# A change to a kernel

A Trainium2 kernel in Tile. Each change is traced through the code before it is run; then its result is given, and at the end why.

## The inputs

From the reference program:

~~~python
D_MODEL = 1024
BATCH = 1
SEQ = 512
DEPTH = 2
GRID_W = 64
CTX_LEN = 256
N_MIXERS = 3
EPS = 1e-6
ROPE_BASE = 10000.0
Q_BLOCK = 128
N_MOD = 6
MLA_HEADS = 8
MLA_NOPE = 128
MLA_ROPE = 64
MLA_V = 128
MLA_Q_RANK = 384
MLA_KV_RANK = 256
HG_HEADS = 8
HG_DK = D_MODEL // HG_HEADS
HG_DV = D_MODEL // HG_HEADS
HG_CHUNK = 64
DF_HEADS = 8
DF_DQK = D_MODEL // (2 * DF_HEADS)
DF_DV = 2 * DF_DQK
D_FF = -(-(8 * D_MODEL) // (3 * 256)) * 256
N_MLA = (DEPTH + N_MIXERS - 1) // N_MIXERS
N_HG = (DEPTH + N_MIXERS - 2) // N_MIXERS
N_DF = DEPTH // N_MIXERS
kernel_name = 'hybrid_mla_hgrn2_diffattn_dit'
_drawn_inputs = setup_inputs
def setup_inputs(seed: int = 0) -> dict:
    key = jax.random.key(seed)
    ks = iter(jax.random.split(key, 40))
    D = D_MODEL
    def nrm(shape, scale):
        return scale * jax.random.normal(next(ks), shape, jnp.float32)
    def gain(shape):
        return 1.0 + nrm(shape, 0.02)
    return {
        'x': nrm((BATCH, SEQ, D), 1.0),
        'c': nrm((BATCH, D), 1.0),
        'ctx': nrm((BATCH, CTX_LEN, D), 1.0),
        'c_ctx': nrm((D,), 1.0),
        'ada_w': nrm((DEPTH, D, N_MOD * D), 0.5 * D ** -0.5),
        'ada_b': nrm((DEPTH, N_MOD * D), 0.02),
        'norm1_w': gain((DEPTH, D)),
        'norm2_w': gain((DEPTH, D)),
        'ffn_w1': nrm((DEPTH, D, D_FF), D ** -0.5),
        'ffn_w3': nrm((DEPTH, D, D_FF), D ** -0.5),
        'ffn_w2': nrm((DEPTH, D_FF, D), D_FF ** -0.5),
        'mla_w_in': nrm((N_MLA, D, MLA_Q_RANK + MLA_KV_RANK + MLA_ROPE), D ** -0.5),
        'mla_q_norm_w': gain((N_MLA, MLA_Q_RANK)),
        'mla_kv_norm_w': gain((N_MLA, MLA_KV_RANK)),
        'mla_w_uq': nrm((N_MLA, MLA_Q_RANK, MLA_HEADS * (MLA_NOPE + MLA_ROPE)), MLA_Q_RANK ** -0.5),
        'mla_w_ukv': nrm((N_MLA, MLA_KV_RANK, MLA_HEADS * (MLA_NOPE + MLA_V)), MLA_KV_RANK ** -0.5),
        'mla_qn_w': gain((N_MLA, MLA_NOPE)),
        'mla_qr_w': gain((N_MLA, MLA_ROPE)),
        'mla_kn_w': gain((N_MLA, MLA_NOPE)),
        'mla_kr_w': gain((N_MLA, MLA_ROPE)),
        'mla_w_o': nrm((N_MLA, MLA_HEADS * MLA_V, D), (MLA_HEADS * MLA_V) ** -0.5),
        'hg_w_in': nrm((N_HG, D, 5 * D), D ** -0.5),
        'hg_lb_logits': nrm((DEPTH, 2, D), 1.0),
        'hg_o_norm_w': gain((N_HG, HG_DV)),
        'hg_w_o': nrm((N_HG, D, D), D ** -0.5),
        'df_w_qkv': nrm((N_DF, D, 3 * D), D ** -0.5),
        'df_qn_w': gain((N_DF, DF_DQK)),
        'df_kn_w': gain((N_DF, DF_DQK)),
        'df_lambda': nrm((N_DF, 4, DF_DQK), 0.1),
        'df_sub_norm_w': gain((N_DF, DF_DV)),
        'df_w_o': nrm((N_DF, D, D), D ** -0.5),
    }
def setup_inputs(seed=0):
    import zlib
    import numpy as np
    out = dict(_drawn_inputs(seed))
    spreads = {}
    factors = {'ctx': 3.735,
     'norm1_w': 7.12,
     'norm2_w': 6.379,
     'mla_q_norm_w': 8.0,
     'mla_kv_norm_w': 8.0,
     'mla_qn_w': 8.0,
     'mla_qr_w': 8.0,
     'mla_kn_w': 8.0,
     'mla_kr_w': 8.0,
     'hg_o_norm_w': 24.232}
    for name, (base, spread) in spreads.items():
        noise = np.random.default_rng([zlib.crc32(name.encode()), seed]).standard_normal(out[name].shape)
        drawn = base * np.exp(spread * noise) if base else spread * noise
        out[name] = jnp.asarray(drawn.astype(out[name].dtype))
    for name, factor in factors.items():
        out[name] = (out[name] * factor).astype(out[name].dtype)
    return out
~~~

## The kernel

This version passes the check below. Parts that the changes do not touch are left out, as marked.

~~~python
import math
from contextlib import ExitStack
import numpy as np
import concourse.bass as bass
import concourse.tile as tile
from concourse import mybir
from concourse.masks import make_identity
F32 = mybir.dt.float32
F32R = mybir.dt.float32r
AF = mybir.ActivationFunctionType
ALU = mybir.AluOpType
AX = mybir.AxisListType
PSUM = bass.MemoryType.PSUM
P = 128
D = 1024
KD = D // P
NL = 512
NC_ = 256
NT = NL + NC_
TT = NT // P
LT = NL // P
FF = 2816
KF = FF // P
H = 8
DN = 128
DR = 64
QR = 384
KVR = 256
EPS = 1e-6
SCALE = 1.0 / math.sqrt(DN + DR)
NEXP = "natural_log_exp_and_others"
SEGS = ((0, 0, NL), (1, NL, NT))
HALF = ((0, 0, NL // 2), (0, NL // 2, NL))
VEC_N1, VEC_N2, VEC_AB, VEC_LB, VEC_ON = 0, 16, 32, 128, 160
VEC_LEN = 161
BC_Q, BC_KV, BC_QN, BC_KN, BC_QR, BC_KR = 0, 384, 640, 768, 896, 960
BC_LEN = 1024
RING = 1024
BT = 3
ADA_HEAD = ((16,), (), (20,), (), (24,), (), (28,), (32, 36, 48, 52, 56, 60))
ADA_HG = ((), (), (), (), (), (), (), (24, 28, 32, 36))
RB = BT * 320
NB3 = BT * 384
class Kernel:
    def __init__(self, tc, a, out, dbg=None):
        self.tc, self.nc, self.a, self.out = tc, tc.nc, a, out
        self.dbg = dbg or {}
        self.ahead = {}
        self.turn = 0
    def pool(self, es, name, bufs=1, space=None, side=None):
        kw = {"reuse_waits": "tile"}
        if space is not None:
            kw["space"] = space
        if side is not None:
            kw["side"] = side
        return es.enter_context(self.tc.tile_pool(name=name, bufs=bufs, **kw))
    def weight(self, name, idx, c0, c1):
        nc = self.nc
        key = (name, idx, c0, c1)
        if key in self.ahead:
            return self.ahead.pop(key)
        src, n = self.a[name][(*idx, slice(None), slice(c0, c1))], c1 - c0
        w = self.ring.tile([P, RING], F32, tag="wf", name="wf", bufs=4)
        hi = self.ring.tile([P, RING], F32R, tag="wh", name="wh", bufs=3)
        lo = self.ring.tile([P, RING], F32R, tag="wl", name="wl", bufs=3)
        nc.sync.dma_start(out=w[:, :n], in_=src)
        nc.scalar.copy(hi[:, :n], w[:, :n])
        nc.gpsimd.tensor_sub(lo[:, :n], w[:, :n], hi[:, :n].bitcast(F32))
        return hi, lo
    def fetch(self, *key):
        self.ahead[key] = self.weight(*key)
    def mm3(self, out, terms):
        nc, n = self.nc, len(terms)
        for i, ((lh, ll), (rh, rl)) in enumerate(terms):
            nc.tensor.matmul(out, lhsT=lh, rhs=rh, start=(i == 0), stop=False)
            nc.tensor.matmul(out, lhsT=lh, rhs=rl, start=False, stop=False)
            nc.tensor.matmul(out, lhsT=ll, rhs=rh, start=False, stop=(i == n - 1))
    def mm3m(self, outs):
        nc = self.nc
        n = len(outs[0][1])
        for i in range(n):
            for out, terms in outs:
                (lh, ll), (rh, rl) = terms[i]
                nc.tensor.matmul(out, lhsT=lh, rhs=rh, start=(i == 0), stop=False)
                nc.tensor.matmul(out, lhsT=lh, rhs=rl, start=False, stop=False)
                nc.tensor.matmul(out, lhsT=ll, rhs=rh, start=False, stop=(i == n - 1))
    def build(self):
        nc, a = self.nc, self.a
        with ExitStack() as es:
            self.const = self.pool(es, "const")
            self.ring = self.pool(es, "ring")
            self.setup()
            self.layer0()
    def setup(self):
        nc, a, const = self.nc, self.a, self.const
        ident = const.tile([P, P], F32, name="ident")
        make_identity(nc, ident)
        self.ident = ident
        ones = const.tile([P, P], F32, name="ones")
        nc.vector.memset(ones, 1.0)
        self.ones = ones
        eps = const.tile([P, 1], F32, name="eps")
        nc.vector.memset(eps, EPS)
        self.eps = eps
        vec = const.tile([P, VEC_LEN], F32, name="vec")
        nc.sync.dma_start(out=vec, in_=a["VEC"])
        self.vec = vec
        cc = const.tile([P, KD, 2], F32, name="cc")
        nc.sync.dma_start(out=cc, in_=a["CC"])
        s32 = const.tile([P, KD, 32], F32, name="s32")
        nc.vector.memset(s32, 0.0)
        nc.scalar.activation(s32[:, :, 0:2], cc, AF.Silu)
        self.s32 = s32
        self.lower_bounds()
        self.mod = [const.tile([P, 48, 2], F32, name=f"mod{l}") for l in range(2)]
        self.nsc = {}
    def ada(self, l, u0, n, pool, ps, tag="ada", bufs=1):
        nc = self.nc
        rows_ps = ps.tile([P, 512], F32, tag=tag, name="rows_ps", bufs=bufs)
        for i in range(n):
            w = self.ring.tile([P, RING], F32, tag="wf", name="adaw", bufs=4)
            nc.sync.dma_start(out=w[:, :D], in_=self.a["ADA"][l, u0 + i])
            for k in range(KD):
                j = k % 4
                nc.tensor.matmul(rows_ps[32 * j:32 * j + 32, i * P:(i + 1) * P], lhsT=self.s32[:, k, :],
                                 rhs=w[:, k * P:(k + 1) * P], start=(k < 4), stop=(k >= 4))
        rows = pool.tile([P, 512], F32, tag="adarow", name="rows", bufs=1)
        nc.scalar.copy(rows[:, :n * P], rows_ps[:, :n * P])
        tp = ps.tile([P, 512], F32, tag=tag, name="ada_t", bufs=bufs)
        for i in range(n):
            nc.tensor.transpose(tp[:, i * P:(i + 1) * P], rows[:, i * P:(i + 1) * P], self.ident)
        s = pool.tile([P, 4, 2], F32, tag="adas", name="adas", bufs=2)
        nc.vector.tensor_reduce(s[:, :n], tp[:, :n * P].rearrange("p (u j c) -> p u c j", u=n, j=4)[:, :, 0:2, :], axis=AX.X, op=ALU.add)
        b = self.vec[:, VEC_AB + l * 48 + u0:VEC_AB + l * 48 + u0 + n]
        nc.vector.tensor_tensor(self.mod[l][:, u0:u0 + n, :], s[:, :n], b.unsqueeze(2).broadcast_to([P, n, 2]), op=ALU.add)
    def norm_scale(self, l, which):
        nc = self.nc
        m0 = 8 if which == 0 else 32
        t = self.const.tile([P, KD, 2], F32, name=f"nsc{l}{which}")
        v0 = (VEC_N1 if which == 0 else VEC_N2) + l * KD
        w = self.vec[:, v0:v0 + KD].unsqueeze(2).broadcast_to([P, KD, 2])
        nc.vector.scalar_tensor_tensor(t, self.mod[l][:, m0:m0 + KD, :], 1.0, w, op0=ALU.add, op1=ALU.mult)
        self.nsc[(l, which)] = t
    def sq_add(self, pool, acc, xk, s, k, c0, c1):
        nc = self.nc
        n = c1 - c0
        if k == 0:
            nc.scalar.activation(acc[:, c0:c1], xk, AF.Square)
            return
        sq = pool.tile([P, NL], F32, tag=f"sq{s}", name="sq", bufs=1)
        nc.scalar.activation(sq[:, :n], xk, AF.Square)
        eng = nc.vector if k == KD - 1 else nc.gpsimd
        eng.tensor_add(acc[:, c0:c1], acc[:, c0:c1], sq[:, :n])
    def norm_rb(self, acc, segs, pool, rb, nt):
        nc = self.nc
        rbs = []
        for i, (s, c0, c1) in enumerate(segs):
            n = c1 - c0
            t4 = n // P
            tp = nt()
            for t in range(t4):
                nc.tensor.transpose(tp[:, t * P:(t + 1) * P], acc[:, c0 + t * P:c0 + (t + 1) * P], self.ident)
            r = pool.tile([P, 3, LT], F32, tag=f"nr{i}", name="nr", bufs=1)
            nc.vector.tensor_reduce(r[:, 0, :t4], tp[:, :n].rearrange("p (t f) -> p t f", f=P), axis=AX.X, op=ALU.add)
            self.sqrt_ins = nc.scalar.activation(r[:, 1, :t4], r[:, 0, :t4], AF.Sqrt, scale=1.0 / D, bias=self.eps)
            nc.vector.reciprocal(r[:, 2, :t4], r[:, 1, :t4])
            dg = pool.tile([P, LT, P], F32, tag="dg", name="dg", bufs=1)
            nc.vector.tensor_tensor(dg[:, :t4], self.ident.unsqueeze(1).broadcast_to([P, t4, P]),
                                    r[:, 2, :t4].unsqueeze(2).broadcast_to([P, t4, P]), op=ALU.mult)
            o = rb(i, c0, c1)
            nc.tensor.matmul(o, lhsT=self.ones, rhs=dg[:, :t4].rearrange("p t f -> p (t f)"), start=True, stop=True)
            rbs.append(o)
        return rbs
    def norm(self, l, which, x, rbs, segs, pool, a_hi, a_lo):
        nc = self.nc
        sc = self.nsc[(l, which)]
        sh0 = 0 if which == 0 else 24
        for k in range(KD):
            t = pool.tile([P, NT], F32, tag="nx", name="nx", bufs=2)
            for (s, c0, c1), rb in zip(segs, rbs):
                sh = self.mod[l][:, sh0 + k, s:s + 1]
                nc.vector.scalar_tensor_tensor(t[:, c0:c1], x[s][:, k, c0 - SEGS[s][1]:c1 - SEGS[s][1]], sc[:, k, s:s + 1], rb,
                                               op0=ALU.mult, op1=ALU.mult)
                nc.scalar.activation(a_hi[:, k, c0:c1], t[:, c0:c1], AF.Identity, bias=sh)
                nc.vector.scalar_tensor_tensor(a_lo[:, k, c0:c1], t[:, c0:c1], sh, a_hi[:, k, c0:c1].bitcast(F32),
                                               op0=ALU.add, op1=ALU.subtract)
    def rsqrt(self, out, v, pool, tag):
        nc = self.nc
        sh = [P, v.shape[-1]]
        lg = pool.tile(sh, F32, tag=tag + "l", name="lg", bufs=2)
        nc.scalar.activation(lg, v, AF.Ln, bias=self.eps)
        y = pool.tile(sh, F32, tag=tag + "y", name="y", bufs=2)
        nc.scalar.activation(y, lg, AF.Exp, scale=-0.5)
        h = pool.tile(sh, F32, tag=tag + "h", name="h", bufs=2)
        nc.vector.tensor_scalar(h, v, -0.5, -0.5 * EPS, op0=ALU.mult, op1=ALU.add)
        w = pool.tile(sh, F32, tag=tag + "w", name="w", bufs=2)
        nc.vector.tensor_mul(w, h, y)
        w2 = pool.tile(sh, F32, tag=tag + "x", name="w2", bufs=2)
        nc.vector.tensor_mul(w2, w, y)
        nc.vector.scalar_tensor_tensor(out, w2, 1.5, y, op0=ALU.add, op1=ALU.mult)
    def rope(self, out, m, tab, pool):
        nc = self.nc
        n = m.shape[1]
        r1 = pool.tile([P, n, DR], F32, tag="rp1", name="rp1", bufs=1)
        nc.gpsimd.tensor_mul(r1, m, tab[:, :, 0, :])
        r2 = pool.tile([P, n, DR], F32, tag="rp2", name="rp2", bufs=1)
        v = [x.rearrange("p t (a b c) -> p t a b c", a=2, b=2) for x in (r2, m, tab[:, :, 1, :])]
        for b in range(2):
            nc.gpsimd.tensor_mul(v[0][:, :, :, b, :], v[1][:, :, :, 1 - b, :], v[2][:, :, :, b, :])
        nc.gpsimd.tensor_add(out.rearrange("p t (a c) -> p t a c", a=2), r1.unsqueeze(2).broadcast_to([P, n, 2, DR]),
                             r2.unsqueeze(2).broadcast_to([P, n, 2, DR]))
    def dump(self, name, ap):
        if name in self.dbg:
            self.nc.sync.dma_start(out=self.dbg[name], in_=ap)
    def dumpx(self, name, x):
        if name in self.dbg:
            for s, c0, c1 in SEGS:
                self.nc.sync.dma_start(out=self.dbg[name][:, :, c0:c1], in_=x[s])
    def layer0(self):
        nc, a, tc = self.nc, self.a, self.tc
        es_act = ExitStack()
        self.act = self.pool(es_act, "act")
        with ExitStack() as mla:
            a_hi = self.act.tile([P, KD, NT], F32R, tag="a_hi", name="a_hi")
            a_lo = self.act.tile([P, KD, NT], F32R, tag="a_lo", name="a_lo")
            with ExitStack() as es:
                self.mla_in(es, mla, a_hi, a_lo)
            oT = self.act.tile([P, H, NT], F32, tag="a_hi", name="oT")
# ... lines 229 to 231 left out
        if "stopo" in self.dbg:
            es_act.close()
            return
        with ExitStack() as es0:
            xp = self.pool(es0, "xp", side="right")
            self.p3 = self.pool(es0, "p3", space=PSUM)
            esc = es0.enter_context(ExitStack())
            xcp = self.pool(esc, "xcp", side="right")
            x = [xp.tile([P, KD, NL], F32, name="xl"), xcp.tile([P, KD, NC_], F32, name="xc")]
            for k in range(KD):
                for s, c0, c1 in SEGS:
                    nc.sync.dma_start(out=x[s][:, k, :], in_=a["XT"][:, k, c0:c1])
            with ExitStack() as es:
                ps = self.pool(es, "psm", space=PSUM)
                spool = self.pool(es, "n1s", side="right")
                acc = spool.tile([P, NT], F32, name="acc")
                with ExitStack() as es2:
                    self.mla_out(es2, oT, x, ps, spool, acc)
                es_act.close()
                self.dumpx("xm0", x)
                acc1 = spool.tile([P, NT], F32, name="acc1")
                with ExitStack() as es2:
                    self.ffn(es2, 0, x, SEGS, acc, ps, spool, acc1)
                self.dumpx("xf0", x)
                es_act = es0.enter_context(ExitStack())
                self.act = self.pool(es_act, "act1")
                f_hi = self.act.tile([P, KD, NT], F32R, tag="a_hi", name="f_hi")
                f_lo = self.act.tile([P, KD, NT], F32R, tag="a_lo", name="f_lo")
                self.norm_scale(1, 0)
                with ExitStack() as es2:
                    npool = self.pool(es2, "n1")
                    rbs = self.norm_rb(acc1, SEGS, npool, lambda i, c0, c1: self.bank(ps)[:, :c1 - c0], lambda: self.bank(ps))
                    self.norm(1, 0, x, rbs, SEGS, npool, f_hi, f_lo)
                    for m in (1, 2):
                        self.fetch("HW", (m, 0), 0, 1024)
                    for u in range(16, 24, 4):
                        self.ada(1, u, 4, npool, self.p3, "L", bufs=3)
            self.dump("a1", f_hi.bitcast(F32))
            esc.close()
            with ExitStack() as es:
                self.layer1(es, x, f_hi, f_lo, es_act)
    def mla_in(self, es, mla, a_hi, a_lo):
        nc, a = self.nc, self.a
        st = self.pool(es, "st", side="right")
        bc = st.tile([P, BC_LEN], F32, name="bc")
        rt = st.tile([P, TT, 2, DR], F32, name="rt")
        ktab = st.tile([P, TT, 2, DR], F32, name="ktab")
        w_hi = st.tile([P, KD, 704], F32R, name="w_hi")
        w_lo = st.tile([P, KD, 704], F32R, name="w_lo")
        ps = self.pool(es, "ps_in", bufs=3, space=PSUM)
        with ExitStack() as es1:
            ap = self.pool(es1, "adap")
            x = [ap.tile([P, KD, c1 - c0], F32, name=f"x0{s}") for s, c0, c1 in SEGS]
            for k in range(KD):
                for s, c0, c1 in SEGS:
                    nc.sync.dma_start(out=x[s][:, k, :], in_=a["XT"][:, k, c0:c1])
            for u in range(0, 16, 4):
                self.ada(0, u, 4, ap, ps, "pa", 3)
            acc = ap.tile([P, NT], F32, name="acc")
            for k in range(KD):
                for s, c0, c1 in SEGS:
                    self.sq_add(ap, acc, x[s][:, k, :], s, k, c0, c1)
            self.norm_scale(0, 0)
            rb = ps.tile([P, NT], F32, tag="tp", name="rb", bufs=1)
            rbs = self.norm_rb(acc, SEGS, ap, lambda i, c0, c1: rb[:, c0:c1], lambda: ps.tile([P, NL], F32, tag="pb", name="nt", bufs=3))
            self.norm(0, 0, x, rbs, SEGS, ap, a_hi, a_lo)
        self.dump("a_hi", a_hi.bitcast(F32))
        for k in range(KD):
            w = self.ring.tile([P, RING], F32, tag="wf", name="wf", bufs=4)
            nc.sync.dma_start(out=w[:, :704], in_=a["WIN"][:, k, :])
            nc.scalar.copy(w_hi[:, k, :], w[:, :704])
            nc.gpsimd.tensor_sub(w_lo[:, k, :], w[:, :704], w_hi[:, k, :].bitcast(F32))
        nc.sync.dma_start(out=bc, in_=a["BC"].partition_broadcast(P))
        nc.sync.dma_start(out=rt, in_=a["ROPE"])
        cn = self.pool(mla, "cn")
        cn_hi = cn.tile([P, 5, NT], F32R, name="cn_hi")
        cn_lo = cn.tile([P, 5, NT], F32R, name="cn_lo")
        kr_hh = cn.tile([P, NT], F32R, name="kr_hh")
        kr_lo = cn.tile([P, NT], F32R, name="kr_lo")
        wqk = cn.tile([P, DN], F32, name="wqk")
        qtab = cn.tile([P, TT, 2, DR], F32, name="qtab")
# ... lines 313 to 325 left out
        def proj(ts):
            pab = [(ps.tile([P, QR], F32, tag="pa", name="pa"), ps.tile([P, 320], F32, tag="pb", name="pb")) for _ in ts]
            self.mm3m([(pab[i][j], [((a_hi[:, k, t * P:(t + 1) * P], a_lo[:, k, t * P:(t + 1) * P]),
                                     (w_hi[:, k, c0:c1], w_lo[:, k, c0:c1])) for k in range(KD)])
                       for i, t in enumerate(ts) for j, (c0, c1) in enumerate(((0, QR), (QR, 704)))])
            return pab
        pabs = proj(range(3))
        for t in range(TT):
# ... lines 334 to 337 left out
            ss = tmp.tile([P, 3], F32, tag="ss", name="ss")
            junk = tmp.tile([P, QR], F32, tag="junk", name="junk")
            for i, (src, n) in enumerate(((pa, QR), (pb[:, 0:KVR], KVR), (pb[:, KVR:320], DR))):
                nc.scalar.activation(junk[:, :n], src, AF.Square, scale=1.0 / math.sqrt(n), accum_out=ss[:, i:i + 1])
            r = tmp.tile([P, 3], F32, tag="r", name="r")
            self.rsqrt(r, ss, tmp, "in")
            c = tmp.tile([P, 6, P], F32, tag="c", name="c")
# ... lines 345 to 347 left out
            m = tmp.tile([P, 1, DR], F32, tag="m", name="m")
            nc.vector.tensor_scalar(m[:, 0, :], pb[:, KVR:320], r[:, 2:3], None, op0=ALU.mult)
            self.rope(c[:, 5:6, :], m, ktab[:, t:t + 1], tmp)
            tp = ps.tile([P, 6, P], F32, tag="tp", name="tp", bufs=1)
# ... lines 352 to 359 left out
    def mla_attend(self, es, oT):
# ... lines 361 to 364 left out
        ps = self.pool(es, "ps_at", bufs=1, space=PSUM)
        arena = self.act.tile([P, 4 * RB + 2 * NB3], F32, tag="a_lo", name="arena")
        raws = arena[:, :4 * RB].rearrange("p (i t c) -> p i t c", i=4, t=BT)
        for h in range(H):
# ... lines 369 to 376 left out
            qk_hi = hp.tile([P, 3, NT], F32R, tag="qk_hi", name="qk_hi")
            qk_lo = hp.tile([P, 2, NT], F32R, tag="qk_lo", name="qk_lo")
            v_hi = hp.tile([P, TT, DN], F32R, tag="v_hi", name="v_hi", bufs=3)
            v_lo = hp.tile([P, TT, DN], F32R, tag="v_lo", name="v_lo", bufs=3)
            for t0 in range(0, TT, BT):
# ... lines 382 to 384 left out
                for t in range(t0, t0 + BT):
                    ts = slice(t * P, (t + 1) * P)
                    if even:
                        pq = ps.tile([P, 512], F32, tag="pq", name="pq", bufs=2)
                        self.mm3(pq[:, 0:384], [((cn_hi[:, k, ts], cn_lo[:, k, ts]), wq[k]) for k in range(3)])
                        nc.scalar.copy(raws[:, i % 4:i % 4 + 3:2, t - t0, 0:192], pq[:, 0:384].rearrange("p (s c) -> p s c", s=2))
                    pk = ps.tile([P, 512], F32, tag="pq", name="pk", bufs=2)
# ... lines 392 to 395 left out
                sq = tmp.tile([P, BT, 5, 64], F32, tag="sq", name="sq", bufs=1)
                nc.scalar.activation(sq.rearrange("p t g c -> p t (g c)"), raw, AF.Square, scale=1.0 / math.sqrt(DN))
                g5 = tmp.tile([P, BT, 5], F32, tag="g5", name="g5")
                nc.vector.tensor_reduce(g5, sq, axis=AX.X, op=ALU.add)
                ss = tmp.tile([P, BT, 3], F32, tag="ss", name="ss")
                nc.vector.tensor_tensor(ss[:, :, 0:3:2], g5[:, :, 0:4:3], g5[:, :, 1:5:3], op=ALU.add)
                nc.vector.tensor_scalar(ss[:, :, 1:2], g5[:, :, 2:3], 2.0, None, op0=ALU.mult)
                r = tmp.tile([P, BT, 3], F32, tag="r", name="r")
# ... lines 404 to 408 left out
                m = tmp.tile([P, BT, DR], F32, tag="m", name="m", bufs=1)
                nc.vector.tensor_tensor(m, raw[:, :, 128:192], r[:, :, 1:2].broadcast_to([P, BT, DR]), op=ALU.mult)
                self.rope(n3[:, :, 2, :], m, qtab[:, t0:t0 + BT], tmp)
                for t in range(t0, t0 + BT):
                    ts = slice(t * P, (t + 1) * P)
                    tp = ps.tile([P, 3, P], F32, tag="tp", name="tp")
# ... lines 415 to 419 left out
            for q0, nq, k0, k1 in ((0, 2, 0, TT), (2, 2, 0, TT), (4, 2, 4, TT)):
                nk = k1 - k0
                pt_hi = tmp.tile([P, TT, 256], F32R, tag="pt_hi", name="pt_hi", bufs=1)
                pt_lo = tmp.tile([P, TT, 256], F32R, tag="pt_lo", name="pt_lo", bufs=1)
                for qi in range(nq):
                    qs = slice((q0 + qi) * P, (q0 + qi + 1) * P)
                    sc = ps.tile([P, NT], F32, tag="sc", name="sc")
# ... lines 427 to 438 left out
                    nm = tmp.tile([P, 1], F32, tag="nm", name="nm")
                    nc.vector.tensor_reduce(nm, sc[:, ks], axis=AX.X, op=ALU.max, negate=True)
                    p = tmp.tile([P, NT], F32, tag="p", name="p")
                    rsum = tmp.tile([P, 1], F32, tag="rsum", name="rsum")
                    nc.scalar.activation(p[:, ks], sc[:, ks], AF.Exp, bias=nm, accum_out=rsum)
                    rinv = tmp.tile([P, 1], F32, tag="rinv", name="rinv")
                    nc.vector.reciprocal(rinv, rsum)
                    nc.vector.tensor_scalar(p[:, ks], p[:, ks], rinv, None, op0=ALU.mult)
                    tp2 = ps.tile([P, TT, P], F32, tag="tp2", name="tp2")
                    for j in range(k0, k1):
                        nc.tensor.transpose(tp2[:, j, :], p[:, j * P:(j + 1) * P], self.ident)
                    js, qq = slice(k0, k1), slice(qi * P, (qi + 1) * P)
                    nc.scalar.copy(pt_hi[:, js, qq], tp2[:, js, :])
                    nc.vector.tensor_sub(pt_lo[:, js, qq], tp2[:, js, :], pt_hi[:, js, qq].bitcast(F32))
                ov = ps.tile([P, 256], F32, tag="ov", name="ov")
                self.mm3(ov, [((v_hi[:, j, :], v_lo[:, j, :]), (pt_hi[:, j, :], pt_lo[:, j, :])) for j in range(k0, k1)])
                nc.scalar.copy(oT[:, h, q0 * P:q0 * P + 256], ov)
            if h == H - 1:
                for n in range(2):
                    self.fetch("MWO", (n,), 0, 1024)
            for u in ADA_HEAD[h]:
                self.ada(u // 48, u % 48, 4, tmp, ps, "pq", bufs=2)
    def residual(self, x, k, pos, gate, segs, pool=None, acc=None):
        nc = self.nc
        for po, (s, c0, c1) in zip(pos, segs):
            xk = x[s][:, k, c0 - SEGS[s][1]:c1 - SEGS[s][1]]
            nc.vector.scalar_tensor_tensor(xk, po, gate[:, s:s + 1], xk, op0=ALU.mult, op1=ALU.add)
            if acc is not None:
                self.sq_add(pool, acc, xk, s, k, c0, c1)
    def po(self, ps, n):
        if n == NL:
            return self.p3.tile([P, n], F32, tag="L", name="po", bufs=3)
        return self.bank(ps)[:, :n]
    def bank(self, ps):
        return ps.tile([P, 512], F32, tag="q", name="q", bufs=5)
    def proj_out(self, ps, terms, segs):
        r = []
        for s, c0, c1 in segs:
            po = self.po(ps, c1 - c0)
            self.mm3(po, [(w, (h[..., c0:c1], l[..., c0:c1])) for w, (h, l) in terms])
            r.append(po)
        return r
    def split_heads(self, oT, n, o_hi, o_lo):
        nc = self.nc
        for h in range(H):
            nc.scalar.copy(o_hi[:, h, :], oT[:, h, :])
            nc.vector.tensor_sub(o_lo[:, h, :], oT[:, h, :], o_hi[:, h, :].bitcast(F32))
    def mla_out(self, es, oT, x, ps, spool, acc):
        nc, a = self.nc, self.a
        op = self.pool(es, "op")
        o_hi = op.tile([P, H, NT], F32R, name="o_hi")
        o_lo = op.tile([P, H, NT], F32R, name="o_lo")
        self.split_heads(oT, NT, o_hi, o_lo)
        for n in range(KD):
            wh, wl = self.weight("MWO", (n,), 0, 1024)
            po = self.proj_out(ps, [((wh[:, k * P:(k + 1) * P], wl[:, k * P:(k + 1) * P]), (o_hi[:, k, :], o_lo[:, k, :]))
                                    for k in range(H)], SEGS)
            self.residual(x, n, po, self.mod[0][:, 16 + n, :], SEGS, spool, acc)
    def strassen_weights(self, raw, w, fs):
        nc = self.nc
        r0, r1 = raw
        b = lambda t, i: t[:, i * w:(i + 1) * w]
        sa = fs.tile([P, RING], F32, tag="ws", name="sa", bufs=2)
        nc.vector.tensor_add(b(sa, 1), b(r1, 0), b(r1, 1))
        nc.vector.tensor_sub(b(sa, 0), b(sa, 1), b(r0, 0))
        sb = fs.tile([P, RING], F32, tag="ws", name="sb", bufs=2)
        nc.vector.tensor_sub(b(sb, 0), b(r0, 0), b(r1, 0))
        nc.vector.tensor_sub(b(sb, 1), b(r0, 1), b(sa, 0))
        for src, c0, c1 in ((r0, 0, 2), (sa, 0, 2), (sb, 0, 2), (r1, 1, 2)):
            n = (c1 - c0) * w
            hi = self.ring.tile([P, RING], F32R, tag="wh", name="sh", bufs=3)
            lo = self.ring.tile([P, RING], F32R, tag="wl", name="sl", bufs=3)
            s = src[:, c0 * w:c1 * w]
            nc.scalar.copy(hi[:, :n], s)
            nc.gpsimd.tensor_sub(lo[:, :n], s, hi[:, :n].bitcast(F32))
            for i in range(c1 - c0):
                yield b(hi, i), b(lo, i)
    def strassen_tokens(self, op, y, T, hn):
        nc = self.nc
        b = lambda i, j: y[:, i, j * hn:(j + 1) * hn]
        nc.gpsimd.tensor_sub(T[:, 0, :], b(0, 1), b(0, 0))
        nc.gpsimd.tensor_sub(T[:, 1, :], b(1, 1), b(0, 1))
        nc.gpsimd.tensor_sub(T[:, 2, :], b(1, 1), T[:, 0, :])
        nc.gpsimd.tensor_sub(T[:, 3, :], b(1, 0), T[:, 2, :])
        for i0, i1, src in ((0, 1, b(0, 0)), (1, 3, y[:, 1, :]), (3, 7, T.rearrange("p a b -> p (a b)"))):
            hi, lo = (op[:, j, i0:i1, :].rearrange("p a b -> p (a b)") for j in range(2))
            nc.scalar.copy(hi, src)
            nc.vector.tensor_sub(lo, src, hi.bitcast(F32))
    def ffn(self, es, l, x, segs, acc, ps, spool=None, acc1=None):
        nc, a = self.nc, self.a
        n = segs[-1][2]
        hn = n // 2
        KP = KD // 2
        dram = self.pool(es, "gd", space=bass.MemoryType.DRAM)
        gd = [dram.tile([P, 2, n], F32, name=f"gd{p}") for p in range(KF // 2)]
        self.norm_scale(l, 1)
        with ExitStack() as es2:
            fs = self.pool(es2, "fs")
            fop = self.pool(es2, "fop")
            ops = [fop.tile([P, 2, 7, hn], F32R, name=f"op{j}") for j in range(KP)]
            st = lambda: fs.tile([P, 4, hn], F32, tag="s", name="s", bufs=4)
            rbs = self.norm_rb(acc, segs, fs, lambda i, c0, c1: self.bank(ps)[:, :c1 - c0], lambda: self.bank(ps))
            sc = self.nsc[(l, 1)]
            for j in range(KP):
                y = st().rearrange("p a b -> p (a b)").rearrange("p (a b) -> p a b", a=2)
                for i, k in enumerate((j, j + KP)):
                    t = fs.tile([P, n], F32, tag="nx", name="nx", bufs=1)
                    for (s, c0, c1), rb in zip(segs, rbs):
                        nc.vector.scalar_tensor_tensor(t[:, c0:c1], x[s][:, k, c0 - SEGS[s][1]:c1 - SEGS[s][1]], sc[:, k, s:s + 1], rb,
                                                       op0=ALU.mult, op1=ALU.mult)
                        nc.scalar.activation(y[:, i, c0:c1], t[:, c0:c1], AF.Identity, bias=self.mod[l][:, 24 + k, s:s + 1])
                self.strassen_tokens(ops[j], y, st(), hn)
            for u in range(40, 48, 4):
                self.ada(l, u, 4, fs, ps, "q", 5)
            for p in range(KF // 2):
                self.ffn_up(l, p, hn, ops, fs, ps, gd[p], st)
        with ExitStack() as es2:
            self.ffn_down(es2, l, x, segs, n, gd, ps, spool, acc1)
    def ffn_up(self, l, p, hn, ops, fs, ps, gd, st):
        nc = self.nc
        cs = []
        for m in ("W1", "W3"):
            raw = []
            for i in range(2):
                w = self.ring.tile([P, RING], F32, tag="wf", name="wf", bufs=4)
                nc.sync.dma_start(out=w, in_=self.a[m][l, 2 * p + i])
                raw.append(w)
            c = st()
            ws = self.strassen_weights(raw, 512, fs)
            def prod(t):
                wh, wl = next(ws)
                self.turn = (self.turn + 3) % 8
                o = (self.bank(ps) if self.turn < 5 else self.p3.tile([P, 512], F32, tag="L", name="o", bufs=3))[:, :hn]
                self.mm3(o, [((wh[:, k * P:(k + 1) * P], wl[:, k * P:(k + 1) * P]), (op[:, 0, t, :], op[:, 1, t, :]))
                             for k, op in enumerate(ops)])
                return o
            add = nc.vector.tensor_add
            nc.scalar.copy(c[:, 3, :], prod(0))
            add(c[:, 0, :], c[:, 3, :], prod(1))
            add(c[:, 1, :], c[:, 3, :], prod(5))
            p5 = prod(3)
            add(c[:, 2, :], c[:, 1, :], prod(4))
            add(c[:, 3, :], c[:, 2, :], p5)
            add(c[:, 1, :], c[:, 1, :], p5)
            add(c[:, 1, :], c[:, 1, :], prod(2))
            add(c[:, 2, :], c[:, 2, :], prod(6))
            cs.append(c.rearrange("p a b -> p (a b)"))
        s, g = cs
        nc.scalar.activation(s, s, AF.Silu)
        nc.vector.tensor_mul(g, g, s)
        nc.sync.dma_start(out=gd, in_=g.rearrange("p (a b) -> p a b", a=2))
    def ffn_down(self, es, l, x, segs, n, gd, ps, spool, acc):
        nc = self.nc
        gp = self.pool(es, "gp")
        chunks = ((0, 6), (6, 11)) if l == 0 else ((0, 11),)
        for p0, p1 in chunks:
            terms_g = []
            for p in range(p0, p1):
                g = gp.tile([P, 2, n], F32, tag="g", name="g", bufs=2)
                nc.sync.dma_start(out=g, in_=gd[p])
                gs = gp.tile([P, 2, 2, n], F32R, tag="gs", name="gs", bufs=8 if l == 0 else 11)
                nc.scalar.copy(gs[:, 0], g)
                nc.vector.tensor_sub(gs[:, 1], g, gs[:, 0].bitcast(F32))
                terms_g += [(gs[:, 0, i, :], gs[:, 1, i, :]) for i in range(2)]
            last = p1 == KF // 2
            k0, k1 = 2 * p0, 2 * p1
            step = -(-(k1 - k0) // (-(-(k1 - k0) // 8)))
            for c in range(KD):
                terms = []
                for k in range(k0, k1, step):
                    m = min(step, k1 - k)
                    wh, wl = self.weight("W2", (l, c), k * P, (k + m) * P)
                    terms += [((wh[:, i * P:(i + 1) * P], wl[:, i * P:(i + 1) * P]), terms_g[k - k0 + i]) for i in range(m)]
                po = self.proj_out(ps, terms, segs)
                self.residual(x, c, po, self.mod[l][:, 40 + c, :], segs, spool if last else None, acc if last else None)
                if last and l == 1:
                    nc.sync.dma_start(out=self.out[:, c, :], in_=x[0][:, c, :])
    def lower_bounds(self):
        nc, c = self.nc, self.const
        l0, l1 = self.vec[:, VEC_LB:VEC_LB + 16], self.vec[:, VEC_LB + 16:VEC_LB + 32]
        mx = c.tile([P, 16], F32, name="lbm")
        nc.vector.tensor_tensor(mx, l0, l1, op=ALU.max)
        e = c.tile([P, 2, 16], F32, name="lbe")
# ... lines 622 to 624 left out
        sm = c.tile([P, 16], F32, name="lbs")
        nc.vector.tensor_add(sm, e[:, 0, :], e[:, 1, :])
        nc.vector.reciprocal(sm, sm)
        self.p0 = c.tile([P, 16], F32, name="p0")
        self.p1 = c.tile([P, 16], F32, name="p1")
        nc.vector.tensor_mul(self.p0, e[:, 0, :], sm)
        nc.vector.tensor_mul(self.p1, e[:, 1, :], sm)
    def layer1(self, es, x, f_hi, f_lo, es_act):
        nc, a = self.nc, self.a
        with ExitStack() as es1:
            spool = self.pool(es1, "n3s", side="right")
            acc = spool.tile([P, NL], F32, name="acc")
            es2 = es1.enter_context(ExitStack())
            oT = self.pool(es2, "oT1", side="right").tile([P, H, NL], F32, name="o1T")
            with ExitStack() as es3:
# ... lines 640 to 642 left out
            o_hi = self.act.tile([P, H, NL], F32R, tag="a_hi", name="o_hi")
            o_lo = self.act.tile([P, H, NL], F32R, tag="a_lo", name="o_lo")
            self.split_heads(oT, NL, o_hi, o_lo)
            segs = SEGS[:1]
            for n in range(KD):
                wh, wl = self.weight("HWO", (n,), 0, 1024)
                sg = segs if n < KD - 1 else HALF
                po = self.proj_out(ps, [((wh[:, k * P:(k + 1) * P], wl[:, k * P:(k + 1) * P]), (o_hi[:, k, :], o_lo[:, k, :]))
                                        for k in range(H)], sg)
                self.residual(x, n, po, self.mod[1][:, 16 + n, :], sg, spool, acc)
            es2.close()
            es_act.close()
            with ExitStack() as es2:
                self.ffn(es2, 1, x, HALF, acc, ps)
    def hgrn(self, es, a_hi, a_lo, oT):
        nc, a = self.nc, self.a
# ... lines 659 to 661 left out
        ps = self.pool(es, "ps_h", space=PSUM)
        msk = hc.tile([P, 6, 32], F32, name="msk")
        nc.sync.dma_start(out=msk, in_=a["MSK"])
        zero = hc.tile([P, 1], F32, name="zero")
        nc.vector.memset(zero, 0.0)
        won = self.vec[:, VEC_ON:VEC_ON + 1]
        iv = None
        for h in range(H):
            pr = self.head_proj(h, a_hi, a_lo, hp, tmp, ps)
            if h % 2 == 0:
                iv = hp.tile([P, TT, 256], F32, tag="iv", name="iv", bufs=2)
                wi = [self.weight("HWI", (h // 2,), s * 1024, (s + 1) * 1024) for s in range(2)]
                for t in range(TT):
                    ts = slice(t * P, (t + 1) * P)
                    pi = self.p3.tile([P, 512], F32, tag="L", name="pi", bufs=3)[:, :256]
# ... lines 677 to 685 left out
    def hproj(self, h, m, ps, a_hi, a_lo, segs, turn=False):
        wh, wl = self.weight("HW", (m, h), 0, 1024)
        r = [self.p3.tile([P, 512], F32, tag="L", name="pz", bufs=3)[:, :c1 - c0] for c0, c1 in segs]
        outs = [(p, [((wh[:, k * P:(k + 1) * P], wl[:, k * P:(k + 1) * P]), (a_hi[:, k, c0:c1], a_lo[:, k, c0:c1])) for k in range(KD)])
                for p, (c0, c1) in zip(r, segs)]
        if turn:
            self.mm3m(outs)
        else:
            for p, terms in outs:
                self.mm3(p, terms)
        return r
    def head_proj(self, h, a_hi, a_lo, hp, tmp, ps):
        nc = self.nc
        X = hp.tile([P, 4, NL], F32, tag="X", name="X", bufs=2)
        F = hp.tile([P, 2, NL], F32, tag="F", name="F", bufs=2)
        Fc = tmp.tile([P, 2, NC_], F32, tag="Fc", name="Fc")
        Kc = tmp.tile([P, 2, NC_], F32, tag="Kc", name="Kc")
        for d, xs in ((1, 1), (0, 2)):
# ... lines 704 to 706 left out
            for z, n, f, k in ((zs[0], NL, F[:, d, :], X[:, xs, :]), (zs[1], NC_, Fc[:, d, :], Kc[:, d, :])):
                sf = tmp.tile([P, NL], F32, tag="sf", name="sf", bufs=3)
                nc.scalar.activation(sf[:, :n], z, AF.Sigmoid)
                nc.vector.tensor_scalar(f, sf[:, :n], p0, p1, op0=ALU.mult, op1=ALU.add)
                sn = tmp.tile([P, NL], F32, tag="sf", name="sn", bufs=3)
# ... lines 712 to 714 left out
        q = tmp.tile([P, NL], F32, tag="q", name="q")
# ... lines 716 to 718 left out
        k0 = tmp.tile([P, NL], F32, tag="k0", name="k0")
        nc.gpsimd.tensor_add(k0, X[:, 1, :], X[:, 2, :])
        gz, = self.hproj(h, 3, ps, a_hi, a_lo, ((0, NL),))
        sg = tmp.tile([P, NL], F32, tag="sf", name="sg", bufs=3)
        nc.scalar.activation(sg, gz, AF.Sigmoid)
        gs = hp.tile([P, NL], F32, tag="gs", name="gs", bufs=2)
        nc.vector.tensor_mul(gs, gz, sg)
        return X, F, Fc, Kc, q, k0, gs
    def head(self, h, ih, pr, oT, tmp, ps, msk, zero, won):
        nc = self.nc
        X, F, Fc, Kc, q, k0, gs = pr
        E = tmp.tile([P, 2, NC_], F32, tag="E", name="E")
# ... lines 731 to 737 left out
        so = ps.tile([P, 4, P], F32, tag="so", name="so")
# ... lines 739 to 741 left out
        S = tmp.tile([P, 2, LT, P], F32, tag="S", name="S")
        nc.scalar.copy(S[:, 1, 0, :], so[:, 1, :])
        nc.scalar.copy(S[:, 0, LT - 1, :], so[:, 0, :])
        lv = ps.tile([P, 8, LT, 32], F32, tag="lv", name="lv")
        T = F
        ps_ = X.ap[0][0]
        for l in range(6):
            L = 0 if l == 0 else 1 << (l - 1)
            if l:
                nb = NL // (2 * L)
                km = tmp.tile([P, NL], F32, tag="km", name="km", bufs=2)
# ... lines 753 to 764 left out
            if l:
                T = self.grow(X, T, L, tmp)
        at = ps.tile([P, LT, P], F32, tag="at", name="at")
        for L in (32, 64):
# ... lines 769 to 773 left out
            T = self.grow(X, T, L, tmp)
        att = tmp.tile([P, LT, P], F32, tag="att", name="att")
        lm = tmp.tile([P, 6, LT, 32], F32, tag="lm", name="lm")
        nc.vector.tensor_tensor(lm, lv[:, 0:6], msk.unsqueeze(2).broadcast_to([P, 6, LT, 32]), op=ALU.mult)
        dg = tmp.tile([P, LT, 32], F32, tag="dg", name="dg")
# ... lines 779 to 786 left out
        for d, slot, tiles in ((1, 1, (0, 1, 2)), (0, 2, (3, 2, 1))):
            kt = self.tok_major([X[:, slot, t * P:(t + 1) * P] for t in tiles], tmp, ps, "kt")
            u = ps.tile([P, 4, P], F32, tag="so", name="u")
# ... lines 790 to 794 left out
        o = ps.tile([P, LT, P], F32, tag="so", name="o")
# ... lines 796 to 800 left out
        ss = tmp.tile([P, LT], F32, tag="ss", name="ss")
        junk = tmp.tile([P, P], F32, tag="junk", name="junk")
        for t in range(LT):
            nc.scalar.activation(junk, o[:, t, :], AF.Square, scale=1.0 / math.sqrt(P), accum_out=ss[:, t:t + 1])
        rt = tmp.tile([P, LT], F32, tag="rt", name="rt")
        nc.scalar.activation(rt, ss, AF.Sqrt, bias=self.eps)
        nc.vector.reciprocal(rt, rt)
        on = tmp.tile([P, LT, P], F32, tag="att", name="on")
        nc.vector.tensor_tensor(on, o, rt.unsqueeze(2).broadcast_to([P, LT, P]), op=ALU.mult)
        tp = ps.tile([P, NL], F32, tag="tp", name="otp")
# ... lines 811 to 813 left out
    def tok_major(self, srcs, tmp, ps, tag):
        nc = self.nc
        tp = ps.tile([P, 4, P], F32, tag="tp", name="tp")
        for i, s in enumerate(srcs):
            nc.tensor.transpose(tp[:, i, :], s, self.ident)
        r = tmp.tile([P, 4, P], F32, tag=tag, name=tag)
        nc.scalar.copy(r[:, :len(srcs)], tp[:, :len(srcs)])
        return r
    def grow(self, X, T, L, tmp):
        nc = self.nc
        nb = NL // (2 * L)
        xv = X.rearrange("p s (m b r) -> p s m b r", m=nb, b=2)
        tv = T.rearrange("p s (m b) -> p s m b", b=2)
        for s, b in ((2, 1), (0, 0)):
            v = xv[:, s:s + 2, :, b, :]
            t = tv[:, :, :, 1 - b].unsqueeze(3).broadcast_to([P, 2, nb, L])
            nc.vector.tensor_tensor(v, v, t, op=ALU.mult)
        n = tmp.tile([P, 2, nb], F32, tag=f"T{2 * L}", name="T")
        nc.vector.tensor_tensor(n, tv[:, :, :, 0], tv[:, :, :, 1], op=ALU.mult)
        return n
def pack(i):
    f = {k: np.asarray(v) for k, v in i.items()}
    def cols(w, n):
        k, m = w.shape
        return np.ascontiguousarray(w.reshape(k // P, P, m // n, n).transpose(2, 1, 0, 3)).reshape(m // n, P, k // P * n)
    def vec(v):
        return v.reshape(-1, P).T
# ... lines 841 to 863 left out
    d["MSK"] = np.ascontiguousarray(np.tile(np.stack(lv, 1), (4, 1, 1)).astype(np.float32))
    row = np.repeat(np.arange(NL // 64, dtype=np.float32), 64)
    col = np.tile(np.arange(64, dtype=np.float32), NL // 64)
# ... lines 867 to 870 left out
    sgn = np.tile(np.repeat(np.array([-1.0, 1.0]), 16), 2)
# ... lines 872 to 874 left out
def kernel(**inputs):
    import concourse.bacc as bacc
    from concourse.bass_utils import run_bass_kernel_spmd
    nc = bacc.Bacc("TRN2", target_bir_lowering=False, num_devices=1)
    arrays = {f"in_{n}": v for n, v in pack(inputs).items()}
    aps = {n[3:]: nc.dram_tensor(n, v.shape, mybir.dt.from_np(v.dtype), kind="ExternalInput").ap() for n, v in arrays.items()}
    out = nc.dram_tensor("out_0_dram", (P, KD, NL), F32, kind="ExternalOutput").ap()
    with tile.TileContext(nc, schedule_with_timeline_sim=True) as tc:
        Kernel(tc, aps, out).build()
    r = run_bass_kernel_spmd(nc, [arrays], core_ids=[0])
    o = np.asarray(r.results[0]["out_0_dram"])
    return np.ascontiguousarray(o.transpose(2, 1, 0)).reshape(1, NL, D)
~~~

## The check

Each version is built for the chip and then run in the instruction-level simulator with its race detector on. The run must end, and the outputs must be finite and agree with the reference within bounds. A version can fail by a data race, a semaphore race, a deadlock, NaN or inf, wrong values, a read of memory that it has not written, or a refusal by the build. The simulator fills memory that was never written with NaN and refuses most reads of bytes that still belong to an earlier tile. Tile gives a tile its slot at its first write; tiles of one tag take their slots in the order in which the code first writes them, while other ready work may be reordered; a deadlock over slots is found when the kernel is built.

## Change 1, to the kernel above

~~~diff
--- before.py
+++ after.py
@@ -39,6 +39,7 @@
 BT = 3
 ADA_HEAD = ((16,), (), (20,), (), (24,), (), (28,), (32, 36, 48, 52, 56, 60))
 ADA_HG = ((), (), (), (), (), (), (), (24, 28, 32, 36))
+KEEP, SB, GSB = (1, 6), (3, 4), (7, 5)
 RB = BT * 320
 NB3 = BT * 384
 class Kernel:
@@ -147,7 +148,7 @@
         if k == 0:
             nc.scalar.activation(acc[:, c0:c1], xk, AF.Square)
             return
-        sq = pool.tile([P, NL], F32, tag=f"sq{s}", name="sq", bufs=1)
+        sq = pool.tile([P, NL], F32, tag="sq", name="sq", bufs=1)
         nc.scalar.activation(sq[:, :n], xk, AF.Square)
         eng = nc.vector if k == KD - 1 else nc.gpsimd
         eng.tensor_add(acc[:, c0:c1], acc[:, c0:c1], sq[:, :n])
@@ -244,12 +245,12 @@
             with ExitStack() as es:
                 ps = self.pool(es, "psm", space=PSUM)
                 spool = self.pool(es, "n1s", side="right")
-                acc = spool.tile([P, NT], F32, name="acc")
+                acc = spool.tile([P, NT], F32, tag="acc", name="acc")
                 with ExitStack() as es2:
                     self.mla_out(es2, oT, x, ps, spool, acc)
                 es_act.close()
                 self.dumpx("xm0", x)
-                acc1 = spool.tile([P, NT], F32, name="acc1")
+                acc1 = spool.tile([P, NT], F32, tag="acc", name="acc1")
                 with ExitStack() as es2:
                     self.ffn(es2, 0, x, SEGS, acc, ps, spool, acc1)
                 self.dumpx("xf0", x)
@@ -513,48 +514,84 @@
             nc.gpsimd.tensor_sub(lo[:, :n], s, hi[:, :n].bitcast(F32))
             for i in range(c1 - c0):
                 yield b(hi, i), b(lo, i)
-    def strassen_tokens(self, op, y, T, hn):
-        nc = self.nc
-        b = lambda i, j: y[:, i, j * hn:(j + 1) * hn]
-        nc.gpsimd.tensor_sub(T[:, 0, :], b(0, 1), b(0, 0))
-        nc.gpsimd.tensor_sub(T[:, 1, :], b(1, 1), b(0, 1))
-        nc.gpsimd.tensor_sub(T[:, 2, :], b(1, 1), T[:, 0, :])
-        nc.gpsimd.tensor_sub(T[:, 3, :], b(1, 0), T[:, 2, :])
-        for i0, i1, src in ((0, 1, b(0, 0)), (1, 3, y[:, 1, :]), (3, 7, T.rearrange("p a b -> p (a b)"))):
-            hi, lo = (op[:, j, i0:i1, :].rearrange("p a b -> p (a b)") for j in range(2))
-            nc.scalar.copy(hi, src)
-            nc.vector.tensor_sub(lo, src, hi.bitcast(F32))
+    def split(self, hi, lo, src, eng):
+        self.nc.scalar.copy(hi, src)
+        eng.tensor_sub(lo, src, hi.bitcast(F32))
     def ffn(self, es, l, x, segs, acc, ps, spool=None, acc1=None):
         nc, a = self.nc, self.a
         n = segs[-1][2]
         hn = n // 2
         KP = KD // 2
+        keep = KEEP[l]
         dram = self.pool(es, "gd", space=bass.MemoryType.DRAM)
-        gd = [dram.tile([P, 2, n], F32, name=f"gd{p}") for p in range(KF // 2)]
+        gd = [dram.tile([P, 2, n], F32, name=f"gd{p}") for p in range(keep, KF // 2)]
+        kept = self.pool(es, "gk")
+        gk = [kept.tile([P, 2, 2, n], F32R, name=f"gk{p}") for p in range(keep)]
         self.norm_scale(l, 1)
         with ExitStack() as es2:
             fs = self.pool(es2, "fs")
             fop = self.pool(es2, "fop")
             ops = [fop.tile([P, 2, 7, hn], F32R, name=f"op{j}") for j in range(KP)]
-            st = lambda: fs.tile([P, 4, hn], F32, tag="s", name="s", bufs=4)
+            st = lambda: fs.tile([P, 4, hn], F32, tag="s", name="s", bufs=SB[l])
             rbs = self.norm_rb(acc, segs, fs, lambda i, c0, c1: self.bank(ps)[:, :c1 - c0], lambda: self.bank(ps))
             sc = self.nsc[(l, 1)]
+            T1 = fs.tile([P, KP, hn], F32, name="T1")
             for j in range(KP):
-                y = st().rearrange("p a b -> p (a b)").rearrange("p (a b) -> p a b", a=2)
+                y = st()
+                y2 = y.rearrange("p a b -> p (a b)").rearrange("p (a b) -> p a b", a=2)
                 for i, k in enumerate((j, j + KP)):
-                    t = fs.tile([P, n], F32, tag="nx", name="nx", bufs=1)
+                    t = fs.tile([P, RING], F32, tag="ws", name="nx", bufs=2)
                     for (s, c0, c1), rb in zip(segs, rbs):
                         nc.vector.scalar_tensor_tensor(t[:, c0:c1], x[s][:, k, c0 - SEGS[s][1]:c1 - SEGS[s][1]], sc[:, k, s:s + 1], rb,
                                                        op0=ALU.mult, op1=ALU.mult)
-                        nc.scalar.activation(y[:, i, c0:c1], t[:, c0:c1], AF.Identity, bias=self.mod[l][:, 24 + k, s:s + 1])
-                self.strassen_tokens(ops[j], y, st(), hn)
+                        nc.scalar.activation(y2[:, i, c0:c1], t[:, c0:c1], AF.Identity, bias=self.mod[l][:, 24 + k, s:s + 1])
+                    for b in range(2):
+                        o = ops[j][:, :, (0, 3, 1, 2)[2 * i + b], :]
+                        self.split(o[:, 0], o[:, 1], y[:, 2 * i + b, :], nc.vector)
+                T = st()[:, 0:3, :]
+                self.strassen_tokens(y, T1[:, j, :], T)
+                self.split(*(ops[j][:, q, 4:7, :].rearrange("p a b -> p (a b)") for q in range(2)), T.rearrange("p a b -> p (a b)"), nc.vector)
             for u in range(40, 48, 4):
                 self.ada(l, u, 4, fs, ps, "q", 5)
             for p in range(KF // 2):
-                self.ffn_up(l, p, hn, ops, fs, ps, gd[p], st)
+                s, g = (self.ffn_first if p == 0 else self.ffn_up)(l, p, hn, ops, fs, ps, st)
+                if p == 0:
+                    for j, op in enumerate(ops):
+                        self.split(op[:, 0, 3, :], op[:, 1, 3, :], T1[:, j, :], nc.vector)
+                s, g = (t.rearrange("p a b -> p (a b)") for t in (s, g))
+                nc.scalar.activation(s, s, AF.Silu)
+                nc.vector.tensor_mul(g, g, s)
+                if p < keep:
+                    self.split(*(gk[p][:, i].rearrange("p a b -> p (a b)") for i in range(2)), g, nc.vector)
+                else:
+                    nc.sync.dma_start(out=gd[p - keep], in_=g.rearrange("p (a b) -> p a b", a=2))
         with ExitStack() as es2:
-            self.ffn_down(es2, l, x, segs, n, gd, ps, spool, acc1)
-    def ffn_up(self, l, p, hn, ops, fs, ps, gd, st):
+            self.ffn_down(es2, l, x, segs, n, gk, gd, ps, spool, acc1)
+    def strassen_tokens(self, y, T1, T):
+        sub = self.nc.gpsimd.tensor_sub
+        sub(T1, y[:, 1, :], y[:, 0, :])
+        sub(T[:, 0, :], y[:, 3, :], y[:, 1, :])
+        sub(T[:, 1, :], y[:, 3, :], T1)
+        sub(T[:, 2, :], y[:, 2, :], T[:, 1, :])
+    def up_bank(self, ps, hn):
+        self.turn = (self.turn + 3) % 8
+        return (self.bank(ps) if self.turn < 5 else self.p3.tile([P, 512], F32, tag="L", name="o", bufs=3))[:, :hn]
+    def ffn_first(self, l, p, hn, ops, fs, ps, st):
+        nc = self.nc
+        c = [st(), st()]
+        for i in range(2):
+            outs = []
+            for m in ("W1", "W3"):
+                wh, wl = self.weight(m, (l, 2 * p + i), 0, 1024)
+                for b in range(2):
+                    terms = [((wh[:, k * P:(k + 1) * P], wl[:, k * P:(k + 1) * P]), tuple(ops[j][:, q, t, :] for q in range(2)))
+                             for j in range(len(ops)) for k, t in ((j, 3 * b), (j + len(ops), 1 + b))]
+                    outs.append((self.up_bank(ps, hn), terms))
+            self.mm3m(outs)
+            for q, (o, _) in enumerate(outs):
+                nc.scalar.copy(c[q // 2][:, 2 * i + q % 2, :], o)
+        return c
+    def ffn_up(self, l, p, hn, ops, fs, ps, st):
         nc = self.nc
         cs = []
         for m in ("W1", "W3"):
@@ -567,8 +604,7 @@
             ws = self.strassen_weights(raw, 512, fs)
             def prod(t):
                 wh, wl = next(ws)
-                self.turn = (self.turn + 3) % 8
-                o = (self.bank(ps) if self.turn < 5 else self.p3.tile([P, 512], F32, tag="L", name="o", bufs=3))[:, :hn]
+                o = self.up_bank(ps, hn)
                 self.mm3(o, [((wh[:, k * P:(k + 1) * P], wl[:, k * P:(k + 1) * P]), (op[:, 0, t, :], op[:, 1, t, :]))
                              for k, op in enumerate(ops)])
                 return o
@@ -582,23 +618,23 @@
             add(c[:, 1, :], c[:, 1, :], p5)
             add(c[:, 1, :], c[:, 1, :], prod(2))
             add(c[:, 2, :], c[:, 2, :], prod(6))
-            cs.append(c.rearrange("p a b -> p (a b)"))
-        s, g = cs
-        nc.scalar.activation(s, s, AF.Silu)
-        nc.vector.tensor_mul(g, g, s)
-        nc.sync.dma_start(out=gd, in_=g.rearrange("p (a b) -> p a b", a=2))
-    def ffn_down(self, es, l, x, segs, n, gd, ps, spool, acc):
+            cs.append(c)
+        return cs
+    def ffn_down(self, es, l, x, segs, n, gk, gd, ps, spool, acc):
         nc = self.nc
         gp = self.pool(es, "gp")
         chunks = ((0, 6), (6, 11)) if l == 0 else ((0, 11),)
+        keep = len(gk)
         for p0, p1 in chunks:
             terms_g = []
             for p in range(p0, p1):
-                g = gp.tile([P, 2, n], F32, tag="g", name="g", bufs=2)
-                nc.sync.dma_start(out=g, in_=gd[p])
-                gs = gp.tile([P, 2, 2, n], F32R, tag="gs", name="gs", bufs=8 if l == 0 else 11)
-                nc.scalar.copy(gs[:, 0], g)
-                nc.vector.tensor_sub(gs[:, 1], g, gs[:, 0].bitcast(F32))
+                if p < keep:
+                    gs = gk[p]
+                else:
+                    g = gp.tile([P, 2, n], F32, tag="g", name="g", bufs=2)
+                    nc.sync.dma_start(out=g, in_=gd[p - keep])
+                    gs = gp.tile([P, 2, 2, n], F32R, tag="gs", name="gs", bufs=GSB[l])
+                    self.split(gs[:, 0], gs[:, 1], g, nc.vector)
                 terms_g += [(gs[:, 0, i, :], gs[:, 1, i, :]) for i in range(2)]
             last = p1 == KF // 2
             k0, k1 = 2 * p0, 2 * p1
~~~

### Trace

1. The diff by hunk.
   - Constants `KEEP, SB, GSB = (1, 6), (3, 4), (7, 5)`, indexed by layer.
   - `sq_add`: tags `sq0`/`sq1` become one tag `sq`, bufs 1.
   - `layer0`: `acc` and `acc1` share tag `acc` in `n1s`, a pool of one buffer.
   - `ffn`: new pool `gk` with `keep` F32R tiles; `gd` holds only the rest. `s` gets 3 or 4 buffers, `nx` moves to tag `ws`, `T1` is new. Operand slot 3 has two lives.
   - `ffn_first`: direct product for p=0, four PSUM banks open at once.
   - `ffn_up` returns `cs`; Silu, multiply and store move to `ffn`.
   - `ffn_down` reads `gk[p]` or reloads `gd[p - keep]`.

2. Does one `sq` buffer stall? Each trip after k=0 writes `sq[:, :n]` by ScalarE, then one add reads it. The next first write waits only for that add, which precedes it in code. The tile is [P, NL] and n is at most 512. No cycle.

3. Can `acc1` overwrite `acc` while it is needed? Both `tile()` calls precede `ffn`, but the slot is taken at first write. The last reads of `acc` are the transposes in `norm_rb`, at the head of `ffn`. `acc1` is first written by the Square for c=0 under `acc if last else None`, in the second chunk of `ffn_down`. All readers of `acc` come earlier in code and wait for nothing of `acc1`.

4. Token combinations. In the old code b(i,j) is K half i, token half j: operands were 0=b00, 1=b10, 2=b11, 3=b01-b00, 4=b11-b01, 5=b11-T0, 6=b10-T2. In the new `y` [P,4,hn], index 2i+b is b(i,b). `(0, 3, 1, 2)[2 * i + b]` sends b00 to 0, b01 to 3, b10 to 1, b11 to 2. `T1`=b01-b00, `T[0]`=b11-b01, `T[1]`=b11-T1, `T[2]`=b10-T[1], the last three into slots 4:7. Slots 4 to 6 equal the old ones; slot 3 holds b01 for now.

5. Is `y` fully written before the splits? For layer 0, hn=384. `y2[:, 0, 0:512]` and `[512:768]` cover flat bytes of `y[:, 0]` and `y[:, 1]`; both activations precede the two splits of that i. For i=1 the same holds from flat 768. `T` is sliced 0:3 and all three rows are written before its flat [P, 3*hn] is split. The unwritten fourth row is never read.

6. `ffn_first`. A weight row is 1024 columns, eight K blocks, because the old code took halves of 512 with block k for operand k. Terms are `(j, 3 * b), (j + len(ops), 1 + b)`: for b=0, W[j]·b00 + W[j+4]·b10; for b=1, W[j]·b01 + W[j+4]·b11. That is the direct product, eight terms each, as `mm3m` needs. Result q goes to `c[q // 2][:, 2 * i + q % 2, :]`: q//2 is W1 or W3, index 2i+b is F block i, token half b. This matches the old output layout, so Silu lands on W1.

7. Could the four interleaved groups clear one another? The PSUM page of the Trainium skill says a first matmul clears written-bits across its whole bank on the quadrants it writes, so two groups that are open at once on the same quadrants and both start must not share one. Each `up_bank` is its own tile, padded to a bank. From turn 0 the values are 3,6,1,4 (q,L,q,q), then 7,2,5,0 (L,q,L,q). At most three `q` of 5 and two `L` of 3. Layer 0 makes 8+140 calls, leaving turn at 148*3 mod 8 = 4, so layer 1 starts 7,2,5,0: also within bounds. Old `rbs` banks are released before.

8. Ring slots: i=0 holds two `wh` and two `wl` of three; i=1's second pair waits for the i=0 matmuls, which need only the first two pairs. The ScalarE copies of i=0 precede the i=1 weights in code. No loop of waits.

9. Slot 3 second life: after p=0, `self.split(op[:, 0, 3, :], op[:, 1, 3, :], T1[:, j, :], ...)` writes b01-b00. Its readers at p=0 are tracked matmuls, and `prod(3)` first reads it at p=1. `T1` is a separate [P, KP, hn] tile, one row per j, all written in the token loop. Both lives have the right writer.

10. Tag `s`, 3 buffers in layer 0. Token loop: y0, T0, y1, then T1's tile reuses y0, free after j=0's subs and splits. In the p loop two tiles live; the next p's W1 takes the third, its W3 waits for the old `s`, freed by `tensor_mul`, emitted earlier. Tag `ws` has nx of 768 or 512 columns inside 1024, each freed by its activations. Neither ordering closes a cycle.

11. `gk`: `[P, 2, 2, n]`, index hi/lo then F block. The split writes flat 2n from `g` of 4hn = 2n, and `ffn_down` reads `gs[:, 0, i, :]`. `gd[p - keep]` is used in both store and load. Reloaded `gs`: layer 0 has 5 in each chunk under 7 buffers, chunk two waiting only on chunk one's matmuls; layer 1 has 5 held at once under 5. Exactly enough.

12. Space, layer 0 up phase, bytes per partition: ring 10*4096=40960; `xl`+`xc` 24576; `acc` 3072 + `sq` 2048; `gk` 12288; ops 4*21504=86016; `s` 18432; `T1` 6144; `ws` 8192; `dg` 2048; `adarow` 2048; small ones 192; constants about 4164 as printed. Sum 210180 against about 208 KiB, some 2.6 KB free. Part of lower_bounds is left out, but those lines leave little room for a large tile. Layer 1: 4164+40960+16384+4096+49152+57344+16384+4096+8192+4096+192 = 205060. Down phase is smaller in both. Both fit, the first narrowly.

13. Engine rules: GpSimd subs read SBUF only; PSUM is read by ScalarE copies and VectorE adds. F32R outputs are written by copy and subtract as before. Pools close in nested order, `gk` outliving `fs`, `fop` and then `gp`. All legal.

14. Weighing: no fault found. The riskiest new access is operand slot 3, b01 at p=0 and `T1` after, closed by the split under `if p == 0` ahead of every `prod(3)`. The thin space margin in layer 0 is the remaining risk. The forecast is that the version passes.

Verdict before the run: it passes the check (chance of passing: 87 in 100).

### Result

The version passed the check.

## Why change 1 passed

A near version deadlocked:

~~~text
DeadlockException: Deadlock detected!
Tile s_5561 (needed by I-5562, InstTensorTensor from kernel.py::572) is waiting for a slot of tag 's' (without tag= or offset=, a tile's tag is its name) of pool 'fs' (bufs=3); all of that tag's slots are held by s_5513, s_5537, s_5542.
Tile wh_5819 (needed by I-5822, InstTensorCopy from kernel.py::68) is waiting for a slot of tag 'wh' (without tag= or offset=, a tile's tag is its name) of pool 'ring' (bufs=3); all of that tag's slots are held by wh_5695, wh_5703, wh_5811.
[cut]
~~~

From that version to this one (the hunks that bear on the fault; 2 others are left out):

~~~diff
--- before.py
+++ after.py
@@ -536,5 +536,5 @@
             rbs = self.norm_rb(acc, segs, fs, lambda i, c0, c1: self.bank(ps)[:, :c1 - c0], lambda: self.bank(ps))
             sc = self.nsc[(l, 1)]
-            T = []
+            T1 = fs.tile([P, KP, hn], F32, name="T1")
             for j in range(KP):
                 y = st()
@@ -549,5 +549,7 @@
                         o = ops[j][:, :, (0, 3, 1, 2)[2 * i + b], :]
                         self.split(o[:, 0], o[:, 1], y[:, 2 * i + b, :], nc.vector)
-                T.append(self.strassen_tokens(y, st()))
+                T = st()[:, 0:3, :]
+                self.strassen_tokens(y, T1[:, j, :], T)
+                self.split(*(ops[j][:, q, 4:7, :].rearrange("p a b -> p (a b)") for q in range(2)), T.rearrange("p a b -> p (a b)"), nc.vector)
             for u in range(40, 48, 4):
                 self.ada(l, u, 4, fs, ps, "q", 5)
@@ -555,8 +557,6 @@
                 s, g = (self.ffn_first if p == 0 else self.ffn_up)(l, p, hn, ops, fs, ps, st)
                 if p == 0:
-                    for op, t in zip(ops, T):
-                        self.split(op[:, 0, 4:7, :].rearrange("p a b -> p (a b)"), op[:, 1, 4:7, :].rearrange("p a b -> p (a b)"),
-                                   t[:, 1:4, :].rearrange("p a b -> p (a b)"), nc.vector)
-                        self.split(op[:, 0, 3, :], op[:, 1, 3, :], t[:, 0, :], nc.vector)
+                    for j, op in enumerate(ops):
+                        self.split(op[:, 0, 3, :], op[:, 1, 3, :], T1[:, j, :], nc.vector)
                 s, g = (t.rearrange("p a b -> p (a b)") for t in (s, g))
                 nc.scalar.activation(s, s, AF.Silu)
@@ -568,11 +568,10 @@
         with ExitStack() as es2:
             self.ffn_down(es2, l, x, segs, n, gk, gd, ps, spool, acc1)
-    def strassen_tokens(self, y, T):
+    def strassen_tokens(self, y, T1, T):
         sub = self.nc.gpsimd.tensor_sub
-        sub(T[:, 0, :], y[:, 1, :], y[:, 0, :])
-        sub(T[:, 1, :], y[:, 3, :], y[:, 1, :])
-        sub(T[:, 2, :], y[:, 3, :], T[:, 0, :])
-        sub(T[:, 3, :], y[:, 2, :], T[:, 2, :])
-        return T
+        sub(T1, y[:, 1, :], y[:, 0, :])
+        sub(T[:, 0, :], y[:, 3, :], y[:, 1, :])
+        sub(T[:, 1, :], y[:, 3, :], T1)
+        sub(T[:, 2, :], y[:, 2, :], T[:, 1, :])
     def up_bank(self, ps, hn):
         self.turn = (self.turn + 3) % 8
~~~

The tightest place is tag `s` of pool `fs`, three slots in layer 0. The token loop takes one tile for `y` and one for `T` at each j. They recycle because `T` is read only by the subtractions and by `self.split(*(ops[j][:, q, 4:7, :]...` in the same trip. What must outlive the loop, b01-b00, sits in its own tile, `T1 = fs.tile([P, KP, hn], F32, name="T1")`.

The near version kept the tile that `strassen_tokens` filled at each j in the list `T` and read it for the last time in the `if p == 0` splits, after `ffn_first`. With T of j=0, T of j=1 and y of j=2 live, T of j=2 has no slot. The message says so: `s_5561` waits while `s_5513`, `s_5537`, `s_5542` hold all three; they are likely those tiles.

Freeing a T needs the `ffn_first` matmuls of both i that read slot 3 of its operand tile, since the slot 3 split overwrites the b01 they read. The i=0 matmuls need operands of all four j, and j=3 never gets its `y`. The stuck matmuls likely also keep `wh_5695`, `wh_5703` and `wh_5811`, so `wh_5819` waits, and with it the i=1 matmuls of W3 that read slot 3.

The deciding rule, a slot is freed only after its tile's last reader, shows in the code and the message.

The trace in hindsight. Step 10 decided the case: it ran the three `s` slots through y0, T0, y1 and the next T, and freed y0 after its own trip's subs and splits. It did not say when a T is freed, which is the point on which the near version failed. Step 9 supplied the other half, `T1` being a separate tile with a row per j; the last step nevertheless named only operand slot 3 as riskiest. Recounted: 148*3 mod 8 = 4; layer 0 sums to 210180 bytes, about 2,600 under about 212,800; layer 1 to 205060; five reloaded `gs` tiles in each of layer 0's two chunks, and five in layer 1. Step 12 rested partly on left-out lines for the constants. The result settles that space doubt and the slot orders of steps 8, 10 and 11 for the build; a simulator pass settles nothing about the chip.

To carry over. When a value's last reader is moved past a later stage, count the live tiles of its tag through the producing loop, and check that the stage does not itself need tiles still waiting for those slots. Keep the long-lived part in a tile of its own.
